# Hybrid transformer layer: sparse attention, gated recurrence and routed experts

A Trainium2 kernel in raw Bass, and a series of changes to it. Each change is traced through the code, then its result is given.

The kernel gives each engine its own instruction stream in one `nc.Block`, and orders the streams only by semaphore counts. Sync loads weight pieces through an eight-slot `ring`; the tensor engine runs the projection jobs through four rotating PSUM banks and puts index scores in `ps[4]` and `ps[5]`, while the scalar and vector engines empty the banks. The expert part loops over eight pairs of experts with 64 slots each, and repeats for up to three further rounds when an expert has more tokens. In each pair, gate and up products go to `ps[0]` and `ps[1]`, the vector engine forms `he`, the tensor engine transposes it into `ps[2]`, and the down products are spread through `ps[7]` and added into `acc`. Every reuse of these buffers is held by a count such as `s_he`, `s_ht`, `s_sp4` or `s_ac`.

## The inputs

The reference program's inputs, by name, type and shape:

~~~text
x: float32 [1, 256, 1024]
w_in: float32 [1, 1024, 5960]
conv_w: float32 [1, 4, 1024]
conv_b: float32 [1, 1024]
lru_wa: float32 [1, 16, 64, 64]
lru_ba: float32 [1, 1024]
lru_wx: float32 [1, 16, 64, 64]
lru_bx: float32 [1, 1024]
lru_lambda: float32 [1, 1024]
kv_norm: float32 [1, 256]
w_uk: float32 [1, 8, 256, 128]
w_uv: float32 [1, 8, 256, 128]
proj_rnn: float32 [1, 1024, 1024]
proj_att: float32 [1, 1024, 1024]
w_out: float32 [1, 1024, 1024]
ln1_g: float32 [1, 1024]
ln1_b: float32 [1, 1024]
w_router: float32 [1024, 16]
router_bias: float32 [16]
exp_w_gate: float32 [1, 16, 1024, 512]
exp_w_up: float32 [1, 16, 1024, 512]
exp_w_down: float32 [1, 16, 512, 1024]
ln2_g: float32 [1, 1024]
ln2_b: float32 [1, 1024]
rel_bias: float32 [32, 8]
~~~

## The kernel

This version passes the check below. Parts that the changes do not touch are left out, as marked.

~~~python
from contextlib import ExitStack
import numpy as np
import concourse.bass as bass
from concourse import mybir
F32 = mybir.dt.float32
I32 = mybir.dt.int32
U32 = mybir.dt.uint32
ALU = mybir.AluOpType
ACT = mybir.ActivationFunctionType
AX = mybir.AxisListType
P = 128
D = 1024
S = 256
KC = D // P
TT = S // P
HEADS = 8
HD = 128
RANK = 256
CC = RANK // P
IDX_HEADS = 8
IDX_DIM = 64
KEEP = 64
CONV = 4
LRU_C = 8.0
BUCKETS = 32
MAX_DIST = 128
EXPERTS = 16
GROUPS = 4
PER_GROUP = EXPERTS // GROUPS
FF = 512
FC = FF // P
ALPHA = 2.0 ** 0.25
LN_EPS = 1e-5
RMS_EPS = 1e-6
SLOTS = 64
PAIRS = EXPERTS // 2
ROUNDS = S // SLOTS
FILL = -3.0e38
TAKEN = -3.4e38
RING = 8
BANKS = 4
def mixer_pieces():
    out = [("ckv", 0), ("ckv", 1), ("kidx", 0)] + [("qidx", c) for c in range(4)]
    out += [("xr", c) for c in range(KC)] + [("g", c) for c in range(KC)]
    out += [("gr", c) for c in range(KC)] + [("ga", c) for c in range(KC)]
    out += [("uk", 0), ("uk", 1), ("uv", 0), ("uv", 1), ("q", 0), ("q", 1)]
    for h in range(HEADS):
        if h + 2 < HEADS:
            out.append(("q", h + 2))
        out.append(("pr", h))
    out += [("pa", c) for c in range(KC)] + [("wo", c) for c in range(KC)]
    return out
PIECES = mixer_pieces()
PIECE_AT = {key: i for i, key in enumerate(PIECES)}
LOADS = [(i, min(2, len(PIECES) - i)) for i in range(0, len(PIECES), 2)]
def mixer_jobs():
    out = [("ckv", 0), ("ckv", 1), ("kidx", 0)] + [("qidx", c) for c in range(4)]
    out += [(k, c) for k in ("xr", "g", "lru", "gr", "ga", "k") for c in range(KC)]
    out += [("v", i) for i in range(4)] + [("q", 0), ("q", 1)]
    for h in range(HEADS):
        if h + 2 < HEADS:
            out.append(("q", h + 2))
        out.append(("pr", h))
    return out + [("pa", c) for c in range(KC)]
JOBS = mixer_jobs()
JOB_AT = {key: j for j, key in enumerate(JOBS)}
SCORE_HEADS = [(0, 2, 4, 6), (1, 3, 5, 7), (0, 2), (1, 3), (4, 6), (5, 7)]
EARLY = (8, 11, 14, 17)
BY_DVE = {"ckv", "q", "v", "pr", "pa"}
def emptied_count(j):
    mine = JOBS[j][0] in BY_DVE
    return mine, sum((k in BY_DVE) == mine for k, _ in JOBS[:j + 1])
def jobs_to_free(i):
    kind, c = PIECES[i]
    last = {"ckv": ("ckv", 1), "uk": ("k", 4 * c + 3), "uv": ("v", 3)}.get(kind, (kind, c))
    return JOB_AT[last] + 1
def hybrid_layer(nc, x, xT, wp, w_widx, conv_w, conv_b, lru_w, lru_ba, lru_bx, lam, kvn, ln1_g, ln1_b,
                 w_router, router_bias, w_gate, w_up, w_down, ln2_g, ln2_b, rel_bias, bucket_hot, out):
    with ExitStack() as ctx:
        def sb(name, shape, dt=F32):
            return ctx.enter_context(nc.sbuf_tensor(name, shape, dt))
        def sem(name):
            return ctx.enter_context(nc.semaphore(name))
        scratch = nc.dram_tensor("bias_scratch", [HEADS, 3 * P], F32, kind="Internal").ap()
        NPAGE = 10
        pages = sb("pages", [P, NPAGE * 2048])
        A_, B_, I_, AP_, T_, XT_, S1_, S2_, R_, F_ = range(NPAGE)
        def page(i, n=1):
            return pages[:, i * 2048:(i + n) * 2048]
        def split(ap, **k):
            names = list(k)
            if len(names) == 1:
                return ap.rearrange("p (a b) -> p a b", a=k[names[0]])
            return ap.rearrange("p (a b c) -> p a b c", a=k[names[0]], b=k[names[1]])
# ... lines 95 to 115 left out
        kiT = pages[:, S1_ * 2048 + 1024:S1_ * 2048 + 1280]
        relu = split(pages[:, S2_ * 2048:S2_ * 2048 + 1024], a=2)
        gel = split(page(F_), a=KC)
        ring = sb("ring", [P, RING, 1024])
# ... lines 120 to 159 left out
        ckvT = sb("ckvT", [P, CC, S])
        wid = sb("wid", [P, TT, IDX_HEADS])
        stat = sb("stat", [P, 16])
        sc = sb("sc", [P, 3 * P])
# ... lines 164 to 176 left out
        ps = [ctx.enter_context(nc.psum_tensor(f"ps{i}", [P, 512], F32)) for i in range(8)]
# ... lines 178 to 189 left out
        s_ln2 = sem("ln2_vectors")
        s_const = sem("constants")
        s_job = sem("job_done")
        s_actE = sem("emptied_by_act")
# ... lines 194 to 224 left out
        s_std = sem("deviation")
        s_x1 = sem("x1_ready")
        s_x1Tp = sem("x1T_in_psum")
        s_x1T = sem("x1T_ready")
        s_rl = sem("router_in_psum")
        s_aff = sem("affinity")
        s_msk = sem("choice_ready")
        s_pos = sem("positions_in_psum")
        s_cnt = sem("count_ready")
        s_hot = sem("one_hot_ready")
        s_hotc = sem("gate_hot_ready")
        s_xgp = sem("gathered_in_psum")
        s_xg = sem("gathered_ready")
        s_wl = [[sem(f"w{'gud'[u]}{e}_loaded") for u in range(3)] for e in range(2)]
        s_hp = sem("hidden_in_psum")
        s_si = sem("silu_done")
        s_he = sem("hidden_ready")
        s_htp = sem("hiddenT_in_psum")
        s_ht = sem("hiddenT_ready")
        s_yp = sem("y_in_psum")
        s_ys = sem("y_ready")
        s_gp = sem("spread_in_psum")
        s_g = sem("spread_ready")
        s_sp4 = sem("spread_out_in_psum")
        s_ac = sem("accumulated")
        s_fin = sem("result_ready")
        s_out = sem("result_stored")
        s_v = sem("vector_chain")
        s_a = sem("scalar_chain")
        s_p = sem("pool_chain")
        SMALL = 14
        block = ctx.enter_context(nc.Block())
        def piece(i):
            return ring[:, i % RING, :]
        def expert_ap(u, p, e):
            src = (w_gate, w_up, w_down)[u]
            a = KC if u < 2 else FC
            return src[bass.ds(p * 2 + e, 1), :, :].rearrange("o p (a b) -> (o p) a b", a=a)
        @block.sync
        def _(sp_e):
            sp_e.dma_start(xT_sb, xT).then_inc(s_xT, 16)
            def ring_load(n):
                i, m = LOADS[n]
                if i >= RING:
                    sp_e.wait_ge(s_job, jobs_to_free(i + m - 1 - RING))
                sp_e.dma_start(ring[:, i % RING:i % RING + m, :],
                               wp[i:i + m, :, :].rearrange("a p b -> p a b")).then_inc(s_ring[n % 4], 16)
# ... lines 272 to 308 left out
            def load_pair(n, p):
                for e in range(2):
                    for u in range(3):
                        if u < 2:
                            sp_e.wait_ge(s_hp, n * 4 + (2 * e + u + 1))
                        else:
                            sp_e.wait_ge(s_yp, n * 2 + (e + 1))
                        sp_e.dma_start(ew[e][u], expert_ap(u, p, e)).then_inc(s_wl[e][u], 16)
# ... lines 317 to 329 left out
        def _(pool):
# ... lines 331 to 334 left out
            pool.memset(causal[:, :], 0.0).then_inc(s_p, 1)
            pool.memset(ones[:, :], 1.0).then_inc(s_const, 1)
            pool.wait_ge(s_p, 4)
            pool.affine_select(out=flip[:, :], in_=flip[:, :], compare_op=ALU.not_equal, fill=1.0, base=1 - P,
                               pattern=[[1, P]], channel_multiplier=1).then_inc(s_const, 1)
            pool.affine_select(out=ident[:, :], in_=ident[:, :], compare_op=ALU.not_equal, fill=1.0, base=0,
                               pattern=[[-1, P]], channel_multiplier=1).then_inc(s_const, 1)
            pool.affine_select(out=before[:, :], in_=before[:, :], compare_op=ALU.is_gt, fill=0.0, base=0,
                               pattern=[[1, P]], channel_multiplier=-1).then_inc(s_const, 1)
            pool.affine_select(out=causal[:, :], in_=causal[:, :], compare_op=ALU.is_ge, fill=FILL, base=P,
                               pattern=[[-1, S]], channel_multiplier=1).then_inc(s_const, 1)
            pool.iota(slot_no[:, :], pattern=[[1, (ROUNDS + 1) * SLOTS]], base=0, channel_multiplier=0,
                      allow_small_or_imprecise_dtypes=True).then_inc(s_const, 1)
            pool.wait_ge(s_mask, 1)
            pool.wait_ge(s_tf, 4)
            for h in range(HEADS):
                if h >= 2:
                    pool.wait_ge(s_bmu, h - 1)
                pool.tensor_tensor(bm[:, h % 2, 0:P], toep[:, h, P:S], work[:, 0:P], ALU.add)
                pool.tensor_tensor(bm[:, h % 2, P:3 * P], toep[:, h, :], work[:, P:3 * P], ALU.add).then_inc(s_bm, 1)
        @block.scalar
        def _(act):
            chain = [0]
            def link(ins):
                chain[0] += 1
                ins.then_inc(s_a, 1)
                act.wait_ge(s_a, chain[0])
            act.wait_ge(s_small, 11 * 16)
            link(act.activation(sp[:, 0, :], lam_sb, ACT.Abs))
            act.activation(sp[:, 1, :], sp[:, 0, :], ACT.Exp, scale=-1.0).then_inc(s_spe, 1)
            def job(kind, c):
                j = JOB_AT[(kind, c)]
                act.wait_ge(s_job, j + 1)
                return ps[j % BANKS]
            for t in range(TT):
                b = job("ckv", t)
                act.activation(lg[:, t, 0:RANK], b[:, 0:RANK], ACT.Square, accum_out=stat[:, t:t + 1]).then_inc(s_sq, 1)
            act.wait_ge(s_ms, 2)
            act.activation(stat[:, 4:6], stat[:, 2:4], ACT.Sqrt).then_inc(s_rms, 1)
            act.activation(kiT, job("kidx", 0)[:, 0:S], ACT.Copy).then_inc(s_actE, 1)
            for c in range(4):
                act.activation(qiT[:, c, :], job("qidx", c)[:, 0:S], ACT.Copy).then_inc(s_actE, 1)
            act.wait_ge(s_bvp, 1)
            act.activation(bvec[:, :], ps[6][0:HEADS, 0:3 * P], ACT.Copy).then_inc(s_bvec, 1)
            def x_rnn(c):
                b = job("xr", c)
                act.activation(xrnn[:, c, CONV - 1:], b[:, 0:S], ACT.Copy).then_inc(s_a, 1)
                chain[0] += 1
                act.activation(conv[:, c, :], b[:, 0:S], ACT.Identity, bias=cb[:, c:c + 1],
                               scale=cw[:, CONV - 1, c:c + 1]).then_inc(s_actE, 1)
            for g in range(6):
                act.wait_ge(s_scp, g + 1)
                if g >= 2:
                    act.wait_ge(s_racc, g - 1)
                act.activation(relu[:, g % 2, :], ps[4 + g % 2][:, :], ACT.Relu, scale=IDX_DIM ** -0.5).then_inc(s_relu, 1)
                x_rnn(g)
            x_rnn(6)
# ... lines 392 to 438 left out
                    act.activation(oT[:, h - 1, :], ps[7][:, 0:S], ACT.Copy).then_inc(s_o, 1)
            for t in range(TT):
                act.wait_ge(s_var, t + 1)
                act.activation(mv[:, t, 2:3], mv[:, t, 2:3], ACT.Sqrt).then_inc(s_std, 1)
                for k in range(2):
                    act.wait_ge(s_x1Tp, 2 * t + k + 1)
                    act.activation(x1T[:, 4 * k:4 * k + 4, t * P:(t + 1) * P], ps[4 + k][:, :].rearrange("p (a b) -> p a b", a=4),
                                   ACT.Copy).then_inc(s_x1T, 1)
                act.wait_ge(s_rl, t + 1)
                act.activation(rt[:, t, 0:EXPERTS], ps[6 + t][:, 0:EXPERTS], ACT.Sigmoid).then_inc(s_aff, 1)
            def gathered(count, k, dst):
                act.wait_ge(s_xgp, count)
                act.activation(dst[:, 4 * k:4 * k + 4, :], ps[3 + k][:, :].rearrange("p (a b) -> p a b", a=4),
                               ACT.Copy).then_inc(s_xg, 1)
            def pair(n, par):
                for e in range(2):
                    act.wait_ge(s_hp, n * 4 + (2 * e + 1))
                    act.wait_ge(s_he, n * 2 + e)
                    act.activation(silu, ps[0][0:SLOTS, :], ACT.Silu).then_inc(s_si, 1)
                    if e == 0:
                        gathered(n * 2 + 3, 0, xg[:, 1 - par])
                    act.wait_ge(s_htp, n * 2 + (e + 1))
                    act.activation(heT, ps[2][:, 0:FC * SLOTS].rearrange("p (a b) -> p a b", a=FC), ACT.Copy).then_inc(s_ht, 1)
                    if e == 0:
                        gathered(n * 2 + 4, 1, xg[:, 1 - par])
                    act.wait_ge(s_yp, n * 2 + (e + 1))
                    act.wait_ge(s_sp4, n * 4)
                    for f in range(2):
                        act.activation(ysb[64 * e:64 * e + 64, f * 512:(f + 1) * 512], ps[5 + f][64 * e:64 * e + 64, :],
                                       ACT.Copy).then_inc(s_ys, 1)
            gathered(1, 0, xg[:, 0])
            gathered(2, 1, xg[:, 0])
            with act.Fori(0, PAIRS, 2) as p:
                pair(p, 0)
                pair(p + 1, 1)
            for b in range(1, ROUNDS):
                with act.If(act.value_load(cnt_i[0:1, b:b + 1], min_val=0, max_val=1)):
                    with act.Fori(0, PAIRS, 2) as p:
                        pair(p + PAIRS * b, 0)
                        pair(p + (PAIRS * b + 1), 1)
            for t in range(TT):
                act.wait_ge(s_var, TT + t + 1)
                act.activation(mv[:, t, 2:3], mv[:, t, 2:3], ACT.Sqrt).then_inc(s_std, 1)
        @block.tensor
        def _(pe):
            def need(kind, c):
                i = PIECE_AT[(kind, c)]
                n = i // 2
                pe.wait_ge(s_ring[n % 4], 16 * (n // 4 + 1))
                return piece(i)
            def start_job(kind, c):
                j = JOB_AT[(kind, c)]
                if j >= BANKS:
                    by_dve, n = emptied_count(j - BANKS)
                    pe.wait_ge(s_dveE if by_dve else s_actE, n)
                return ps[j % BANKS]
            pe.wait_ge(s_xT, 16)
            for c in range(CC):
                w = need("ckv", c).rearrange("p (k n) -> p k n", k=KC)
                for t in range(TT):
                    for k in range(KC):
                        ins = pe.matmul(ps[t][:, c * P:(c + 1) * P], xT_sb[:, k, t * P:(t + 1) * P], w[:, k, :],
                                        start=(k == 0), stop=(k == KC - 1))
            pe.wait_ge(s_small, 11 * 16)
            for t in range(TT):
                for k in range(KC):
                    ins = pe.matmul(ps[t][:, RANK:RANK + IDX_HEADS], xT_sb[:, k, t * P:(t + 1) * P], widx_w[:, k, :],
                                    start=(k == 0), stop=(k == KC - 1))
                ins.then_inc(s_job, 1)
            def plain(kind, c, rhs, wait=None):
                w = need(kind, c)
                o = start_job(kind, c)
                if wait:
                    pe.wait_ge(*wait)
                for k in range(KC):
                    ins = pe.matmul(o[:, 0:S], w[:, k * P:(k + 1) * P], rhs[:, k, :], start=(k == 0), stop=(k == KC - 1))
                ins.then_inc(s_job, 1)
            plain("kidx", 0, xT_sb)
            for c in range(4):
                plain("qidx", c, xT_sb)
            pe.matmul(ps[6][0:HEADS, 0:3 * P], relb[:, :], bhot, start=True, stop=True).then_inc(s_bvp, 1)
            pe.wait_ge(s_actE, 5)
            def scores(g):
                if g >= 2:
                    pe.wait_ge(s_relu, g - 1)
                t = 0 if g < 2 else 1
                n = P if t == 0 else S
                for i, h in enumerate(SCORE_HEADS[g]):
                    r = 64 * (h % 2)
                    ins = pe.matmul(ps[4 + g % 2][:, i * n:(i + 1) * n], qiT[r:r + 64, h // 2, t * P:(t + 1) * P],
                                    kiT[r:r + 64, 0:n], start=True, stop=True)
                ins.then_inc(s_scp, 1)
            for c in range(KC):
                if c < 6:
                    scores(c)
                plain("xr", c, xT_sb)
            pe.wait_ge(s_const, 6)
            pe.wait_ge(s_ckv, TT)
            for c in range(CC):
                for t in range(TT):
                    ins = pe.transpose(ps[7][:, c * S + t * P:c * S + (t + 1) * P], ckv[:, t, c * P:(c + 1) * P], ident[:, :])
            ins.then_inc(s_ckvTp, 1)
            for c in range(KC):
                plain("g", c, xT_sb)
            pe.wait_ge(s_lruw, 64)
# ... lines 544 to 577 left out
            def logits(h):
                pe.wait_ge(s_dveE, emptied_count(JOB_AT[("q", h)])[1])
                pe.wait_ge(s_actE, emptied_count(JOB_AT[("k", h)])[1])
                if h >= 2:
                    pe.wait_ge(s_lm, h - 1)
                o = ps[4 + h % 2]
                pe.matmul(o[:, 0:P], q_sb[:, h, 0:P], kT[:, h, 0:P], start=True, stop=True)
                pe.matmul(o[:, P:3 * P], q_sb[:, h, P:S], kT[:, h, :], start=True, stop=True).then_inc(s_lp, 1)
            def probs_T(h):
                pe.wait_ge(s_pn, h + 1)
                if h >= 1:
                    pe.wait_ge(s_pt, h)
                for i in range(3):
                    ins = pe.transpose(ps[6][:, i * P:(i + 1) * P], lg[:, h % 2, i * P:(i + 1) * P], ident[:, :])
                ins.then_inc(s_ptp, 1)
            def values(h):
                pe.wait_ge(s_pt, h + 1)
                if h >= 1:
                    pe.wait_ge(s_o, h)
                pe.matmul(ps[7][:, 0:S], v_sb[:, 0, h * HD:(h + 1) * HD], pT[:, 0:S], start=True, stop=False)
                pe.matmul(ps[7][:, P:S], v_sb[:, 1, h * HD:(h + 1) * HD], pT[:, S:3 * P], start=False,
                          stop=True).then_inc(s_op, 1)
# ... lines 600 to 643 left out
            pe.matmul(ps[2][:, 32:48], ones[:, :], m1, start=False, stop=True).then_inc(s_pos, 1)
            def gather(k):
                for i in range(4):
                    for t in range(TT):
                        ins = pe.matmul(ps[3 + k][:, i * P:(i + 1) * P],
                                        x1[:, t, (4 * k + i) * P:(4 * k + i + 1) * P], hot[:, t, :],
                                        start=(t == 0), stop=(t == TT - 1))
                ins.then_inc(s_xgp, 1)
            def gather_next(n, k):
                pe.wait_ge(s_hot, n + 2)
                pe.wait_ge(s_xg, n * 2 + (k + 1))
                gather(k)
            def hidden(n, e, par):
                pe.wait_ge(s_xg, n * 2 + 2)
                for u in range(2):
                    pe.wait_ge(s_wl[e][u], n * 16 + 16)
                    if u == 0:
                        pe.wait_ge(s_si, n * 2 + e)
                    else:
                        pe.wait_ge(s_he, n * 2 + e)
                    for k in range(KC):
                        ins = pe.matmul(ps[u][0:SLOTS, :], xg[:, par, k, 64 * e:64 * e + 64], ew[e][u][:, k, :],
                                        start=(k == 0), stop=(k == KC - 1))
                    ins.then_inc(s_hp, 1)
            def hidden_T(n, e):
                pe.wait_ge(s_const, 6)
                pe.wait_ge(s_he, n * 2 + (e + 1))
                pe.wait_ge(s_ht, n * 2 + e)
                for f in range(FC):
                    ins = pe.transpose(ps[2][:, f * SLOTS:(f + 1) * SLOTS], he[:, f * P:(f + 1) * P],
                                       ident[0:SLOTS, 0:SLOTS])
                ins.then_inc(s_htp, 1)
            def down(n, e):
                pe.wait_ge(s_wl[e][2], n * 16 + 16)
                pe.wait_ge(s_ht, n * 2 + (e + 1))
                pe.wait_ge(s_ys, n * 4 + 2 * e)
                for f in range(2):
                    for k in range(FC):
                        ins = pe.matmul(ps[5 + f][64 * e:64 * e + 64, :], heT[:, k, :],
                                        ew[e][2][:, k, f * 512:(f + 1) * 512], start=(k == 0), stop=(k == FC - 1))
                ins.then_inc(s_yp, 1)
            def spread_T(n):
                pe.wait_ge(s_hotc, n + 1)
                pe.wait_ge(s_ac, n * 4)
                for t in range(TT):
                    ins = pe.transpose(ps[7][:, t * P:(t + 1) * P], hotc[:, t, :], ident[:, :])
                ins.then_inc(s_gp, 1)
            def spread_out(n):
                pe.wait_ge(s_g, n + 1)
                pe.wait_ge(s_ys, n * 4 + 4)
                for i in range(4):
                    t, f = i // 2, i % 2
                    pe.wait_ge(s_ac, n * 4 + i)
                    pe.matmul(ps[7][:, :], spread[:, t, :], ysb[:, f * 512:(f + 1) * 512], start=True,
                              stop=True).then_inc(s_sp4, 1)
            def pair(n, par):
                hidden(n, 0, par)
                spread_T(n)
                gather_next(n, 0)
                hidden_T(n, 0)
                gather_next(n, 1)
                down(n, 0)
                hidden(n, 1, par)
                hidden_T(n, 1)
                down(n, 1)
                spread_out(n)
            pe.wait_ge(s_hot, 1)
            gather(0)
            gather(1)
            with pe.Fori(0, PAIRS, 2) as p:
                pair(p, 0)
                pair(p + 1, 1)
            for b in range(1, ROUNDS):
                with pe.If(pe.value_load(cnt_i[0:1, b:b + 1], min_val=0, max_val=1)):
                    with pe.Fori(0, PAIRS, 2) as p:
                        pair(p + PAIRS * b, 0)
                        pair(p + (PAIRS * b + 1), 1)
        @block.vector
        def _(dve):
            chain = [0]
            def link(ins):
                chain[0] += 1
                ins.then_inc(s_v, 1)
                dve.wait_ge(s_v, chain[0])
            def job(kind, c):
                j = JOB_AT[(kind, c)]
                dve.wait_ge(s_job, j + 1)
                return ps[j % BANKS]
            link(dve.memset(xrnn[:, :, 0:CONV - 1], 0.0))
            dve.wait_ge(s_spe, 1)
            z, w, w2, h_ = sp[:, 1, :], sp[:, 2, :], sp[:, 3, :], sp[:, 4, :]
            link(dve.tensor_scalar(w, z, 2.0, None, ALU.add))
            link(dve.reciprocal(w, w))
            link(dve.tensor_tensor(w, w, z, ALU.mult))
            link(dve.tensor_tensor(w2, w, w, ALU.mult))
            link(dve.tensor_scalar(h_, w2, 1.0 / 17, 1.0 / 15, ALU.mult, ALU.add))
            for d in (13, 11, 9, 7, 5, 3, 1):
                link(dve.tensor_tensor(h_, h_, w2, ALU.mult))
                link(dve.tensor_scalar(h_, h_, 1.0 / d, None, ALU.add))
            link(dve.tensor_tensor(h_, h_, w, ALU.mult))
            link(dve.tensor_scalar(sp[:, 5, :], lam_sb, -1.0, 0.0, ALU.mult, ALU.max))
            link(dve.scalar_tensor_tensor(sp[:, 5, :], h_, 2.0, sp[:, 5, :], ALU.mult, ALU.add))
            link(dve.tensor_scalar(sp[:, 6, :], sp[:, 5, :], LRU_C, None, ALU.mult))
            dve.tensor_scalar(sp[:, 7, :], sp[:, 5, :], -LRU_C, None, ALU.mult).then_inc(s_sp, 1)
            for t in range(TT):
                dve.wait_ge(s_sq, t + 1)
                dve.tensor_scalar(stat[:, 2 + t:3 + t], stat[:, t:t + 1], 1.0 / RANK, RMS_EPS, ALU.mult,
                                  ALU.add).then_inc(s_ms, 1)
            dve.wait_ge(s_rms, 1)
            link(dve.reciprocal(stat[:, 6:8], stat[:, 4:6]))
            for t in range(TT):
                b = job("ckv", t)
                dve.tensor_scalar(ckv[:, t, :], b[:, 0:RANK], stat[:, 6 + t:7 + t], None, ALU.mult).then_inc(s_ckv, 1)
                dve.tensor_scalar(wid[:, t, :], b[:, RANK:RANK + IDX_HEADS], IDX_HEADS ** -0.5, None,
                                  ALU.mult).then_inc(s_dveE, 1)
            dve.wait_ge(s_dveE, 2)
            dve.wait_ge(s_const, 6)
            for g in range(6):
                dve.wait_ge(s_relu, g + 1)
                t = 0 if g < 2 else 1
                n = P if t == 0 else S
                o = sc[:, 0:P] if t == 0 else sc[:, P:3 * P]
                mask = causal[:, P:S] if t == 0 else causal[:, :]
                for i, h in enumerate(SCORE_HEADS[g]):
                    ins = dve.scalar_tensor_tensor(o, relu[:, g % 2, i * n:(i + 1) * n], wid[:, t, h:h + 1],
                                                   mask if h == 0 else o, ALU.mult, ALU.add)
                    if h == SCORE_HEADS[g][-1]:
                        ins.then_inc(s_racc, 1)
                        dve.wait_ge(s_racc, g + 1)
                    else:
                        link(ins)
            for t in range(TT):
                src = sc[:, 0:P] if t == 0 else sc[:, P:3 * P]
                dst = work[:, 0:P] if t == 0 else work[:, P:3 * P]
                for i in range(KEEP // 8):
                    link(dve.max(top[:, :], src))
                    link(dve.match_replace(dst, top[:, :], src, TAKEN))
                    src = dst
            link(dve.tensor_scalar(work[:, :], work[:, :], (TAKEN + FILL) / 2, -1e30, ALU.is_ge, ALU.mult))
            link(dve.tensor_tensor(work[:, 0:P], work[:, 0:P], causal[:, P:S], ALU.add))
            dve.tensor_tensor(work[:, P:3 * P], work[:, P:3 * P], causal[:, :], ALU.add).then_inc(s_mask, 1)
            def convolve(c):
                dve.wait_ge(s_actE, emptied_count(JOB_AT[("xr", c)])[1])
                for k in (2, 1, 0):
                    ins = dve.scalar_tensor_tensor(conv[:, c, :], xrnn[:, c, k:k + S], cw[:, k, c:c + 1], conv[:, c, :],
                                                   ALU.mult, ALU.add)
                    if k:
                        link(ins)
                ins.then_inc(s_conv, 1)
# ... lines 793 to 802 left out
            dve.wait_ge(s_conv, KC + 1)
            link(dve.tensor_scalar(conv_tmp, page(R_), 1.0, None, ALU.add))
            link(dve.reciprocal(conv_tmp, conv_tmp))
            dve.tensor_tensor(page(R_), page(R_), conv_tmp, ALU.mult).then_inc(s_sqa, 1)
            dve.wait_ge(s_sqo, 1)
            link(dve.tensor_tensor(page(I_), page(I_), page(R_), ALU.mult))
            for c in range(KC):
                ins = dve.tensor_tensor_scan(rr[:, c, :], aa[:, c, :], ii[:, c, :], 0.0, ALU.mult, ALU.add)
                ins.then_inc(s_v, 1)
                chain[0] += 1
# ... lines 813 to 817 left out
            def q_out(h):
                dve.tensor_scalar(q_sb[:, h, :], job("q", h)[:, 0:S], HD ** -0.5, None, ALU.mult).then_inc(s_dveE, 1)
            q_out(0)
            q_out(1)
            for h in range(HEADS):
# ... lines 823 to 827 left out
                o = ps[4 + b]
                link(dve.tensor_tensor_reduce(lg[:, b, 0:P], o[:, 0:P], bm[:, b, 0:P], 1.0, -3.0e38, ALU.add, ALU.max,
                                              hst[:, b, 0:1]))
                ins = dve.tensor_tensor_reduce(lg[:, b, P:3 * P], o[:, P:3 * P], bm[:, b, P:3 * P], 1.0, -3.0e38,
                                               ALU.add, ALU.max, hst[:, b, 1:2])
                ins.then_inc(s_bmu, 1)
                dve.wait_ge(s_bmu, h + 1)
# ... lines 835 to 842 left out
            for c in range(KC):
                link(dve.tensor_tensor(tmpm, job("pa", c)[:, 0:S], sig_a[:, c, :], ALU.mult))
                dve.tensor_tensor(merged[:, c, :], merged[:, c, :], tmpm, ALU.add).then_inc(s_dveE, 1)
                dve.wait_ge(s_dveE, emptied_count(JOB_AT[("pa", c)])[1])
            def norm(t, zt, gv, bv, count):
                for f in range(2):
                    link(dve.bn_stats(stats[:, t, f, :], zt[:, f * 512:(f + 1) * 512]))
                link(dve.bn_aggr(mv[:, t, 0:2], stats[:, t, :, :].rearrange("p a b -> p (a b)")))
                dve.tensor_scalar(mv[:, t, 2:3], mv[:, t, 1:2], LN_EPS, None, ALU.add).then_inc(s_var, 1)
                dve.wait_ge(s_std, count)
                link(dve.reciprocal(mv[:, t, 3:4], mv[:, t, 2:3]))
                link(dve.tensor_scalar(zt, zt, mv[:, t, 0:1], mv[:, t, 3:4], ALU.subtract, ALU.mult))
                link(dve.tensor_tensor(zt, zt, gv, ALU.mult))
                return dve.tensor_tensor(zt, zt, bv, ALU.add)
            big = -3.0e38
            def route(t):
                r = rt[:, t, :]
                aff, sel, cho, gat = r[:, 0:16], r[:, 16:32], r[:, 32:48], r[:, 48:64]
                dve.wait_ge(s_aff, t + 1)
                link(dve.tensor_tensor(sel, aff, rb_sb[:, :], ALU.add))
                s4 = sel.rearrange("p (g e) -> p g e", e=PER_GROUP)
                hi, lo = r[:, 64:72].rearrange("p (g e) -> p g e", e=2), r[:, 72:80].rearrange("p (g e) -> p g e", e=2)
# ... lines 865 to 872 left out
                link(dve.tensor_tensor(b4, b4, c4, ALU.max))
                link(dve.tensor_tensor(gs[:, 0:4], a4, b4, ALU.add))
                t8, i8 = r[:, 64:72], r[:, 72:80]
                link(dve.max(t8, gs))
# ... lines 877 to 879 left out
                for g in range(GROUPS):
                    ins = dve.tensor_scalar(cho[:, 4 * g:4 * g + 4], sel[:, 4 * g:4 * g + 4], gat[:, g:g + 1], None, ALU.add)
                    link(ins)
                link(dve.max(t8, cho))
                link(dve.max_index(i8.bitcast(U32), t8, cho))
                link(dve.tensor_copy(a4[:, 0:2], i8[:, 0:2].bitcast(U32)))
                link(dve.tensor_scalar(gat, slot_no[:, 0:16], a4[:, 0:1], None, ALU.is_equal))
                link(dve.scalar_tensor_tensor(cho, slot_no[:, 0:16], a4[:, 1:2], gat, ALU.is_equal, ALU.add))
                link(dve.tensor_tensor(gat, cho, aff, ALU.mult))
                link(dve.tensor_reduce(a4[:, 2:3], gat, AX.X, ALU.add))
                link(dve.reciprocal(a4[:, 3:4], a4[:, 2:3]))
                dve.tensor_scalar(gat, gat, a4[:, 3:4], None, ALU.mult).then_inc(s_msk, 1)
            dve.wait_ge(s_x, 16)
            for t in range(TT):
                dve.wait_ge(s_wo, t + 1)
                for f in range(2):
                    link(dve.scalar_tensor_tensor(x1[:, t, f * 512:(f + 1) * 512], x_sb[:, t, f * 512:(f + 1) * 512], ALPHA,
                                                  ps[2 * t + f][:, :], ALU.mult, ALU.add))
                if t == 0:
                    dve.wait_ge(s_ln1, 32)
# ... lines 900 to 906 left out
            for t in range(TT):
                link(dve.scalar_tensor_tensor(rt[:, t, 64:80], ps[2][:, 16 * t:16 * t + 16], 1.0, rt[:, t, 32:48], ALU.add,
                                              ALU.mult))
                link(dve.tensor_scalar(rt[:, t, 64:80], rt[:, t, 64:80], -1.0, None, ALU.add))
            def one_hots(p, b):
                src = slot_no[:, SLOTS * b:SLOTS * (b + 1)].unsqueeze(1).to_broadcast([P, 2, SLOTS])
                for t in range(TT):
                    ins = dve.tensor_tensor(hot[:, t, :].rearrange("p (e s) -> p e s", e=2), src,
                                            rt[:, t, bass.ds(p * 2 + 64, 2)].unsqueeze(2).to_broadcast([P, 2, SLOTS]),
                                            ALU.is_equal)
                ins.then_inc(s_hot, 1)
            def gate_hots(p):
                for t in range(TT):
                    ins = dve.tensor_tensor(hotc[:, t, :].rearrange("p (e s) -> p e s", e=2),
                                            hot[:, t, :].rearrange("p (e s) -> p e s", e=2),
                                            rt[:, t, bass.ds(p * 2 + 48, 2)].unsqueeze(2).to_broadcast([P, 2, SLOTS]),
                                            ALU.mult)
                ins.then_inc(s_hotc, 1)
            one_hots(0, 0)
            dve.wait_ge(s_hot, 1)
            gate_hots(0)
            link(dve.tensor_reduce(cnt[:, 0:1], ps[2][:, 32:48], AX.X, ALU.max))
            for b in range(1, ROUNDS):
                link(dve.tensor_scalar(cnt[:, b:b + 1], cnt[:, 0:1], float(SLOTS * b), None, ALU.is_gt))
            dve.tensor_copy(cnt_i[:, :], cnt[:, :]).then_inc(s_cnt, 1)
            def pair(n, pn, bn):
                dve.wait_ge(s_xgp, n * 2 + 2)
                one_hots(pn, bn)
                dve.wait_ge(s_gp, n + 1)
                dve.tensor_copy(spread, ps[7][:, 0:S].rearrange("p (a b) -> p a b", a=TT)).then_inc(s_g, 1)
                dve.wait_ge(s_hot, n + 2)
                gate_hots(pn)
                for e in range(2):
                    dve.wait_ge(s_hp, n * 4 + (2 * e + 2))
                    dve.wait_ge(s_si, n * 2 + (e + 1))
                    dve.wait_ge(s_htp, n * 2 + e)
                    dve.tensor_tensor(he, ps[1][0:SLOTS, :], silu, ALU.mult).then_inc(s_he, 1)
                for i in range(4):
                    t, f = i // 2, i % 2
                    dve.wait_ge(s_sp4, n * 4 + (i + 1))
                    a = acc[:, t, f * 512:(f + 1) * 512]
                    dve.tensor_tensor(a, ps[7][:, :], a, ALU.add).then_inc(s_ac, 1)
                dve.wait_ge(s_ac, n * 4 + 4)
            def all_pairs(b):
                with dve.Fori(0, PAIRS - 1) as p:
                    pair(p + PAIRS * b, p + 1, b)
                pair(PAIRS * (b + 1) - 1, 0, b + 1)
            all_pairs(0)
            dve.wait_ge(s_cnt, 1)
            for b in range(1, ROUNDS):
                with dve.If(dve.value_load(cnt_i[0:1, b:b + 1], min_val=0, max_val=1)):
                    all_pairs(b)
            dve.wait_ge(s_ln2, 32)
            for t in range(TT):
                norm(t, acc[:, t, :], ln2v[:, 0, :], ln2v[:, 1, :], TT + t + 1).then_inc(s_fin, 1)
def laid_out(a):
    a = {k: np.ascontiguousarray(v) for k, v in a.items()}
    x, w_in = a["x"][0], a["w_in"][0]
    sizes = (1024, 1024, HEADS * HD, RANK, IDX_HEADS * IDX_DIM, IDX_DIM, IDX_HEADS, D, D)
    w_xr, w_g, w_q, w_ckv, w_qi, w_ki, w_wi, w_gr, w_ga = np.split(w_in, np.cumsum(sizes)[:-1], axis=1)
    def cols(w, c):
        return w[:, c * P:(c + 1) * P].reshape(KC, P, P).transpose(1, 0, 2).reshape(P, 1024)
# ... lines 969 to 972 left out
    for kind, c in PIECES:
# ... lines 974 to 977 left out
        elif kind == "wo":
            w = a["w_out"][0][c * P:(c + 1) * P, :]
        else:
            w = cols(by_kind[kind], c)
        pieces.append(w)
    def features(v, n=KC):
        return v.reshape(n, P).T
# ... lines 985 to 1005 left out
def kernel(**inputs):
    import concourse.bacc as bacc
    from concourse.bass_utils import run_bass_kernel_spmd
    nc = bacc.Bacc("TRN2", target_bir_lowering=False, num_devices=1)
    arrays = laid_out(inputs)
    args = [nc.dram_tensor(n, v.shape, mybir.dt.from_np(v.dtype), kind="ExternalInput").ap() for n, v in arrays.items()]
    args.append(nc.dram_tensor("out", [S, D], F32, kind="ExternalOutput").ap())
    hybrid_layer(nc, *args)
    r = run_bass_kernel_spmd(nc, [arrays], core_ids=[0])
    return r.results[0]["out"].reshape(1, S, D)
~~~

## The check

Each version is built for the chip and then run in the instruction-level simulator with its race detector on. The run must end, and the outputs must be finite and agree with the reference within bounds. A version can fail by a data race (a PSUM bank conflict among them), a semaphore race, a deadlock, NaN or inf, wrong values, a read of memory that it has not written, or a refusal by the build. The simulator fills memory that was never written with NaN and refuses most reads of bytes that still belong to an earlier tile.

## Change 1, to the kernel above

~~~diff
--- before.py
+++ after.py
@@ -239,6 +239,7 @@
         s_hp = sem("hidden_in_psum")
         s_si = sem("silu_done")
         s_he = sem("hidden_ready")
+        s_turn = sem("hidden_may_be_transposed")
         s_htp = sem("hiddenT_in_psum")
         s_ht = sem("hiddenT_ready")
         s_yp = sem("y_in_psum")
@@ -359,6 +360,8 @@
                 chain[0] += 1
                 ins.then_inc(s_a, 1)
                 act.wait_ge(s_a, chain[0])
+            for free in (s_si, s_ht, s_ys):
+                act.sem_inc(free, 1)
             act.wait_ge(s_small, 11 * 16)
             link(act.activation(sp[:, 0, :], lam_sb, ACT.Abs))
             act.activation(sp[:, 1, :], sp[:, 0, :], ACT.Exp, scale=-1.0).then_inc(s_spe, 1)
@@ -453,16 +456,16 @@
             def pair(n, par):
                 for e in range(2):
                     act.wait_ge(s_hp, n * 4 + (2 * e + 1))
-                    act.wait_ge(s_he, n * 2 + e)
+                    act.wait_ge(s_he, n * 2 + (e + 1))
                     act.activation(silu, ps[0][0:SLOTS, :], ACT.Silu).then_inc(s_si, 1)
                     if e == 0:
                         gathered(n * 2 + 3, 0, xg[:, 1 - par])
-                    act.wait_ge(s_htp, n * 2 + (e + 1))
+                    act.wait_ge(s_htp, n * 2 + (e + 2))
                     act.activation(heT, ps[2][:, 0:FC * SLOTS].rearrange("p (a b) -> p a b", a=FC), ACT.Copy).then_inc(s_ht, 1)
                     if e == 0:
                         gathered(n * 2 + 4, 1, xg[:, 1 - par])
                     act.wait_ge(s_yp, n * 2 + (e + 1))
-                    act.wait_ge(s_sp4, n * 4)
+                    act.wait_ge(s_sp4, n * 4 + 1)
                     for f in range(2):
                         act.activation(ysb[64 * e:64 * e + 64, f * 512:(f + 1) * 512], ps[5 + f][64 * e:64 * e + 64, :],
                                        ACT.Copy).then_inc(s_ys, 1)
@@ -492,6 +495,8 @@
                     by_dve, n = emptied_count(j - BANKS)
                     pe.wait_ge(s_dveE if by_dve else s_actE, n)
                 return ps[j % BANKS]
+            for free in (s_htp, s_sp4):
+                pe.sem_inc(free, 1)
             pe.wait_ge(s_xT, 16)
             for c in range(CC):
                 w = need("ckv", c).rearrange("p (k n) -> p k n", k=KC)
@@ -658,25 +663,25 @@
                 for u in range(2):
                     pe.wait_ge(s_wl[e][u], n * 16 + 16)
                     if u == 0:
-                        pe.wait_ge(s_si, n * 2 + e)
+                        pe.wait_ge(s_si, n * 2 + (e + 1))
                     else:
-                        pe.wait_ge(s_he, n * 2 + e)
+                        pe.wait_ge(s_he, n * 2 + (e + 1))
                     for k in range(KC):
                         ins = pe.matmul(ps[u][0:SLOTS, :], xg[:, par, k, 64 * e:64 * e + 64], ew[e][u][:, k, :],
                                         start=(k == 0), stop=(k == KC - 1))
                     ins.then_inc(s_hp, 1)
             def hidden_T(n, e):
-                pe.wait_ge(s_const, 6)
-                pe.wait_ge(s_he, n * 2 + (e + 1))
-                pe.wait_ge(s_ht, n * 2 + e)
+                pe.wait_ge(s_he, n * 2 + (e + 2))
+                pe.wait_ge(s_ht, n * 2 + (e + 1))
+                pe.sem_inc(s_turn, 1)
                 for f in range(FC):
                     ins = pe.transpose(ps[2][:, f * SLOTS:(f + 1) * SLOTS], he[:, f * P:(f + 1) * P],
                                        ident[0:SLOTS, 0:SLOTS])
                 ins.then_inc(s_htp, 1)
             def down(n, e):
                 pe.wait_ge(s_wl[e][2], n * 16 + 16)
-                pe.wait_ge(s_ht, n * 2 + (e + 1))
-                pe.wait_ge(s_ys, n * 4 + 2 * e)
+                pe.wait_ge(s_ht, n * 2 + (e + 2))
+                pe.wait_ge(s_ys, n * 4 + (2 * e + 1))
                 for f in range(2):
                     for k in range(FC):
                         ins = pe.matmul(ps[5 + f][64 * e:64 * e + 64, :], heT[:, k, :],
@@ -684,16 +689,16 @@
                 ins.then_inc(s_yp, 1)
             def spread_T(n):
                 pe.wait_ge(s_hotc, n + 1)
-                pe.wait_ge(s_ac, n * 4)
+                pe.wait_ge(s_ac, n * 4 + 1)
                 for t in range(TT):
                     ins = pe.transpose(ps[7][:, t * P:(t + 1) * P], hotc[:, t, :], ident[:, :])
                 ins.then_inc(s_gp, 1)
             def spread_out(n):
                 pe.wait_ge(s_g, n + 1)
-                pe.wait_ge(s_ys, n * 4 + 4)
+                pe.wait_ge(s_ys, n * 4 + 5)
                 for i in range(4):
                     t, f = i // 2, i % 2
-                    pe.wait_ge(s_ac, n * 4 + i)
+                    pe.wait_ge(s_ac, n * 4 + (i + 1))
                     pe.matmul(ps[7][:, :], spread[:, t, :], ysb[:, f * 512:(f + 1) * 512], start=True,
                               stop=True).then_inc(s_sp4, 1)
             def pair(n, par):
@@ -729,6 +734,8 @@
                 j = JOB_AT[(kind, c)]
                 dve.wait_ge(s_job, j + 1)
                 return ps[j % BANKS]
+            for free in (s_he, s_ac):
+                dve.sem_inc(free, 1)
             link(dve.memset(xrnn[:, :, 0:CONV - 1], 0.0))
             dve.wait_ge(s_spe, 1)
             z, w, w2, h_ = sp[:, 1, :], sp[:, 2, :], sp[:, 3, :], sp[:, 4, :]
~~~

The change starts seven semaphores at one through `sem_inc`, raises waits on them in the scalar and tensor blocks, adds `s_turn` and drops the `s_const` wait in `hidden_T`. Two things are to be checked: whether the vector block's `pair` reads `silu` and `ps[7]` only after the writes its `s_si` and `s_sp4` waits stand for, and whether `ident` is complete when `hidden_T` reads it.

`act.sem_inc` puts `s_si` at 1 before any `Silu`. In the vector block's `pair` the wait is still `dve.wait_ge(s_si, n * 2 + (e + 1))`, which is 1 for `n = 0`, `e = 0`. The other two waits in that loop are `s_hp` at 2 and `s_htp` at 0, and the earlier waits of `pair`, on `s_xgp`, `s_gp` and `s_hot`, need no `Silu`. `hidden(0, 0)` reaches 2 on `s_hp` without any `Silu`, since its own `s_si` and `s_he` waits ask for 1 and both start at 1. So the product into `he` may read `silu` while the scalar engine is still writing it.

`s_sp4` has the same fault: it starts at 1, and `dve.wait_ge(s_sp4, n * 4 + (i + 1))` asks for 1 at `i = 0`, before any matmul of `spread_out`. That read of `ps[7]` stands after both products into `he` in the vector stream, so the `silu` read is met first.

`ident` is safe. The tensor stream passes `pe.wait_ge(s_const, 6)` before the `ckv` transposes, long before `hidden_T`, and that is the count the dropped line asked for.

The first product of the first pair races with its `Silu`.

Verdict: it fails with a data race.

Result: the version failed with a data race.

~~~text
RaceCondition: Single-core race (core 0)
READ(ring) without proper synchronization with prior op WRITE(ring) which is Activation instruction #145, but this READ is only synchronized with Activation instructions through #144.
Prior Instruction I-724 : ACT Activation wait:S[hidden_ready]>=R[Activation_tmp_721] out=[dt.float32@ring_set+2048:[[8192, 64], [1, 512]]] in=[dt.float32@ps0_set:[[512, 64], [1, 512]], 0, 1, 0] func=ActivationFunctionType.Silu  update:S[silu_done]++1
Current Instruction I-3959 : DVE TensorTensor wait:S[hiddenT_in_psum]>=R[DVE_tmp_3908] out=[dt.float32@ring_set+2560:[[8192, 64], [1, 512]]] in=[dt.float32@ps1_set:[[512, 64], [1, 512]], dt.float32@ring_set+2048:[[8192, 64], [1, 512]]] op=AluOpType.mult  update:S[hidden_ready]++1
~~~

## Change 2, to the kernel above

~~~diff
--- before.py
+++ after.py
@@ -666,7 +666,6 @@
                                         start=(k == 0), stop=(k == KC - 1))
                     ins.then_inc(s_hp, 1)
             def hidden_T(n, e):
-                pe.wait_ge(s_const, 6)
                 pe.wait_ge(s_he, n * 2 + (e + 1))
                 pe.wait_ge(s_ht, n * 2 + e)
                 for f in range(FC):
~~~

The change removes the wait for `s_const` to reach 6 from the start of `hidden_T`. Two things are to be checked: whether an earlier wait in the tensor engine's own stream already guarantees that `ident` is complete before `hidden_T` reads it, and whether the remaining waits on `s_he` and `s_ht` order every access to `he` and `ps[2]` around the transposes.

The tensor stream has another `pe.wait_ge(s_const, 6)`, after the `xr` jobs and before the `ckv` transposes, which read `ident` themselves. It stands outside every loop and branch, ahead of the expert part. No printed line lowers `s_const`, so the deleted wait asked for a count already reached. The pool block's six printed increments include the `affine_select` that completes `ident`, and no printed line writes `ident` afterwards.

`hidden_T(n, e)` waits for `s_he` at `n * 2 + (e + 1)`, so product number 2n+e+1 has filled `he`. The next product waits for `s_htp` at 2n+e+1, which the last of these four transposes raises, so `he` is not overwritten under them. For `ps[2]`, `s_ht` at `n * 2 + e` means every earlier copy into `heT` has read the bank, and the scalar copy waits for `s_htp` at 2n+e+1 before it reads. On the first trip, the vector engine's `link`ed read of `ps[2][:, 32:48]` precedes the first `he` product, so `s_he` at 1 covers it too.

Verdict: it passes the check.

Result: the version passed the check.

## Change 3, on top of change 2

~~~diff
--- before.py
+++ after.py
@@ -239,6 +239,7 @@
         s_hp = sem("hidden_in_psum")
         s_si = sem("silu_done")
         s_he = sem("hidden_ready")
+        s_turn = sem("hidden_may_be_transposed")
         s_htp = sem("hiddenT_in_psum")
         s_ht = sem("hiddenT_ready")
         s_yp = sem("y_in_psum")
@@ -359,6 +360,8 @@
                 chain[0] += 1
                 ins.then_inc(s_a, 1)
                 act.wait_ge(s_a, chain[0])
+            for free in (s_si, s_ht, s_ys):
+                act.sem_inc(free, 1)
             act.wait_ge(s_small, 11 * 16)
             link(act.activation(sp[:, 0, :], lam_sb, ACT.Abs))
             act.activation(sp[:, 1, :], sp[:, 0, :], ACT.Exp, scale=-1.0).then_inc(s_spe, 1)
@@ -453,16 +456,16 @@
             def pair(n, par):
                 for e in range(2):
                     act.wait_ge(s_hp, n * 4 + (2 * e + 1))
-                    act.wait_ge(s_he, n * 2 + e)
+                    act.wait_ge(s_he, n * 2 + (e + 1))
                     act.activation(silu, ps[0][0:SLOTS, :], ACT.Silu).then_inc(s_si, 1)
                     if e == 0:
                         gathered(n * 2 + 3, 0, xg[:, 1 - par])
-                    act.wait_ge(s_htp, n * 2 + (e + 1))
+                    act.wait_ge(s_htp, n * 2 + (e + 2))
                     act.activation(heT, ps[2][:, 0:FC * SLOTS].rearrange("p (a b) -> p a b", a=FC), ACT.Copy).then_inc(s_ht, 1)
                     if e == 0:
                         gathered(n * 2 + 4, 1, xg[:, 1 - par])
                     act.wait_ge(s_yp, n * 2 + (e + 1))
-                    act.wait_ge(s_sp4, n * 4)
+                    act.wait_ge(s_sp4, n * 4 + 1)
                     for f in range(2):
                         act.activation(ysb[64 * e:64 * e + 64, f * 512:(f + 1) * 512], ps[5 + f][64 * e:64 * e + 64, :],
                                        ACT.Copy).then_inc(s_ys, 1)
@@ -492,6 +495,8 @@
                     by_dve, n = emptied_count(j - BANKS)
                     pe.wait_ge(s_dveE if by_dve else s_actE, n)
                 return ps[j % BANKS]
+            for free in (s_htp, s_sp4):
+                pe.sem_inc(free, 1)
             pe.wait_ge(s_xT, 16)
             for c in range(CC):
                 w = need("ckv", c).rearrange("p (k n) -> p k n", k=KC)
@@ -658,24 +663,25 @@
                 for u in range(2):
                     pe.wait_ge(s_wl[e][u], n * 16 + 16)
                     if u == 0:
-                        pe.wait_ge(s_si, n * 2 + e)
+                        pe.wait_ge(s_si, n * 2 + (e + 1))
                     else:
-                        pe.wait_ge(s_he, n * 2 + e)
+                        pe.wait_ge(s_he, n * 2 + (e + 1))
                     for k in range(KC):
                         ins = pe.matmul(ps[u][0:SLOTS, :], xg[:, par, k, 64 * e:64 * e + 64], ew[e][u][:, k, :],
                                         start=(k == 0), stop=(k == KC - 1))
                     ins.then_inc(s_hp, 1)
             def hidden_T(n, e):
-                pe.wait_ge(s_he, n * 2 + (e + 1))
-                pe.wait_ge(s_ht, n * 2 + e)
+                pe.wait_ge(s_he, n * 2 + (e + 2))
+                pe.wait_ge(s_ht, n * 2 + (e + 1))
+                pe.sem_inc(s_turn, 1)
                 for f in range(FC):
                     ins = pe.transpose(ps[2][:, f * SLOTS:(f + 1) * SLOTS], he[:, f * P:(f + 1) * P],
                                        ident[0:SLOTS, 0:SLOTS])
                 ins.then_inc(s_htp, 1)
             def down(n, e):
                 pe.wait_ge(s_wl[e][2], n * 16 + 16)
-                pe.wait_ge(s_ht, n * 2 + (e + 1))
-                pe.wait_ge(s_ys, n * 4 + 2 * e)
+                pe.wait_ge(s_ht, n * 2 + (e + 2))
+                pe.wait_ge(s_ys, n * 4 + (2 * e + 1))
                 for f in range(2):
                     for k in range(FC):
                         ins = pe.matmul(ps[5 + f][64 * e:64 * e + 64, :], heT[:, k, :],
@@ -689,10 +695,10 @@
                 ins.then_inc(s_gp, 1)
             def spread_out(n):
                 pe.wait_ge(s_g, n + 1)
-                pe.wait_ge(s_ys, n * 4 + 4)
+                pe.wait_ge(s_ys, n * 4 + 5)
                 for i in range(4):
                     t, f = i // 2, i % 2
-                    pe.wait_ge(s_ac, n * 4 + i)
+                    pe.wait_ge(s_ac, n * 4 + (i + 1))
                     pe.matmul(ps[7][:, :], spread[:, t, :], ysb[:, f * 512:(f + 1) * 512], start=True,
                               stop=True).then_inc(s_sp4, 1)
             def pair(n, par):
@@ -728,6 +734,8 @@
                 j = JOB_AT[(kind, c)]
                 dve.wait_ge(s_job, j + 1)
                 return ps[j % BANKS]
+            for free in (s_he, s_ac):
+                dve.sem_inc(free, 1)
             link(dve.memset(xrnn[:, :, 0:CONV - 1], 0.0))
             dve.wait_ge(s_spe, 1)
             z, w, w2, h_ = sp[:, 1, :], sp[:, 2, :], sp[:, 3, :], sp[:, 4, :]
@@ -937,15 +945,15 @@
                 gate_hots(pn)
                 for e in range(2):
                     dve.wait_ge(s_hp, n * 4 + (2 * e + 2))
-                    dve.wait_ge(s_si, n * 2 + (e + 1))
-                    dve.wait_ge(s_htp, n * 2 + e)
+                    dve.wait_ge(s_si, n * 2 + (e + 2))
+                    dve.wait_ge(s_htp, n * 2 + (e + 1))
                     dve.tensor_tensor(he, ps[1][0:SLOTS, :], silu, ALU.mult).then_inc(s_he, 1)
                 for i in range(4):
                     t, f = i // 2, i % 2
-                    dve.wait_ge(s_sp4, n * 4 + (i + 1))
+                    dve.wait_ge(s_sp4, n * 4 + (i + 2))
                     a = acc[:, t, f * 512:(f + 1) * 512]
                     dve.tensor_tensor(a, ps[7][:, :], a, ALU.add).then_inc(s_ac, 1)
-                dve.wait_ge(s_ac, n * 4 + 4)
+                dve.wait_ge(s_ac, n * 4 + 5)
             def all_pairs(b):
                 with dve.Fori(0, PAIRS - 1) as p:
                     pair(p + PAIRS * b, p + 1, b)
~~~

The change starts seven semaphores at one through `sem_inc`, raises waits on them in the scalar, tensor and vector blocks, and adds the counter `s_turn`. Two things are to be checked: whether the `s_ac` wait in `spread_T` holds its transposes until the previous pair's last accumulation has read `ps[7]`, and whether the vector block's `pair` writes `he` only after the previous transposes have read it.

`dve.sem_inc` puts `s_ac` at 1, and each pair's accumulations add 4. `spread_T` still has `pe.wait_ge(s_ac, n * 4)`. For `n = 1` that asks for 4, which is the start plus three accumulations of pair 0. `spread_out(0)` had already waited for 4 before its fourth matmul. The fourth accumulation, `t = 1`, `f = 1`, reads all of `ps[7]` after that matmul and is not counted.

No other tensor wait covers it. `hidden(1, 0)` asks `s_si` and `s_he` for 3, which pair 0's two experts supply earlier, and `s_hotc` at 2 comes from a `gate_hots` that precedes the accumulations. So the transposes into `ps[7][:, t * P:(t + 1) * P]` may run beside that vector read. The Trainium skill, page "PSUM — Partial Sum Buffer", calls a tensor write and a vector read of one bank and quadrant at once a collision.

For `he`, the vector wait is `s_htp` at `n * 2 + (e + 1)`: the start plus all 2n+e earlier transpose groups, so that place holds. The bank of `ps[7]` does not.

Verdict: it fails with a data race.

Result: the version failed with a data race.

~~~text
PsumBankConflict: PSUM bank conflict (core 0): PE WRITE(ps7) and the earlier DVE READ(ps7) both use PSUM bank 7, partitions 0-31, and nothing orders them: the earlier instruction is DVE instruction #321 and engine PE is only synchronized with DVE instructions through #320. Two engines may not access one 2048-byte PSUM bank within the same 32-partition quadrant at the same time, reads included and whether or not their bytes overlap (here partitions 0-127 on DVE and 0-127 on PE): the bank is one single-ported RAM per partition and the hardware does not arbitrate. On trn2 the NEFF runs to completion and NRT reports TRAINIUM_NC_ERROR_TYPE_PSUM_COLLISION (NRT_EXEC_COMPLETED_WITH_ERR, code 1004), a colliding read can return corrupted data and a colliding Activation or DVE write is mostly dropped; measured for every pairing of a PE write, an Activation read or write and a DVE read or write in one block, clean across quadrants and across banks. Order the two with a semaphore wait, or put them on different banks. (neuron-cc's scheduler fences such pairs, in a pass concourse does not run; Tile serializes the accesses to each PSUM bank.)
[cut]
~~~

## Change 4, on top of change 2

~~~diff
--- before.py
+++ after.py
@@ -239,6 +239,7 @@
         s_hp = sem("hidden_in_psum")
         s_si = sem("silu_done")
         s_he = sem("hidden_ready")
+        s_turn = sem("hidden_may_be_transposed")
         s_htp = sem("hiddenT_in_psum")
         s_ht = sem("hiddenT_ready")
         s_yp = sem("y_in_psum")
@@ -359,6 +360,8 @@
                 chain[0] += 1
                 ins.then_inc(s_a, 1)
                 act.wait_ge(s_a, chain[0])
+            for free in (s_si, s_ht, s_ys):
+                act.sem_inc(free, 1)
             act.wait_ge(s_small, 11 * 16)
             link(act.activation(sp[:, 0, :], lam_sb, ACT.Abs))
             act.activation(sp[:, 1, :], sp[:, 0, :], ACT.Exp, scale=-1.0).then_inc(s_spe, 1)
@@ -453,16 +456,16 @@
             def pair(n, par):
                 for e in range(2):
                     act.wait_ge(s_hp, n * 4 + (2 * e + 1))
-                    act.wait_ge(s_he, n * 2 + e)
+                    act.wait_ge(s_he, n * 2 + (e + 1))
                     act.activation(silu, ps[0][0:SLOTS, :], ACT.Silu).then_inc(s_si, 1)
                     if e == 0:
                         gathered(n * 2 + 3, 0, xg[:, 1 - par])
-                    act.wait_ge(s_htp, n * 2 + (e + 1))
+                    act.wait_ge(s_htp, n * 2 + (e + 2))
                     act.activation(heT, ps[2][:, 0:FC * SLOTS].rearrange("p (a b) -> p a b", a=FC), ACT.Copy).then_inc(s_ht, 1)
                     if e == 0:
                         gathered(n * 2 + 4, 1, xg[:, 1 - par])
                     act.wait_ge(s_yp, n * 2 + (e + 1))
-                    act.wait_ge(s_sp4, n * 4)
+                    act.wait_ge(s_sp4, n * 4 + 1)
                     for f in range(2):
                         act.activation(ysb[64 * e:64 * e + 64, f * 512:(f + 1) * 512], ps[5 + f][64 * e:64 * e + 64, :],
                                        ACT.Copy).then_inc(s_ys, 1)
@@ -492,6 +495,8 @@
                     by_dve, n = emptied_count(j - BANKS)
                     pe.wait_ge(s_dveE if by_dve else s_actE, n)
                 return ps[j % BANKS]
+            for free in (s_htp, s_sp4):
+                pe.sem_inc(free, 1)
             pe.wait_ge(s_xT, 16)
             for c in range(CC):
                 w = need("ckv", c).rearrange("p (k n) -> p k n", k=KC)
@@ -658,24 +663,25 @@
                 for u in range(2):
                     pe.wait_ge(s_wl[e][u], n * 16 + 16)
                     if u == 0:
-                        pe.wait_ge(s_si, n * 2 + e)
+                        pe.wait_ge(s_si, n * 2 + (e + 1))
                     else:
-                        pe.wait_ge(s_he, n * 2 + e)
+                        pe.wait_ge(s_he, n * 2 + (e + 1))
                     for k in range(KC):
                         ins = pe.matmul(ps[u][0:SLOTS, :], xg[:, par, k, 64 * e:64 * e + 64], ew[e][u][:, k, :],
                                         start=(k == 0), stop=(k == KC - 1))
                     ins.then_inc(s_hp, 1)
             def hidden_T(n, e):
-                pe.wait_ge(s_he, n * 2 + (e + 1))
-                pe.wait_ge(s_ht, n * 2 + e)
+                pe.wait_ge(s_he, n * 2 + (e + 2))
+                pe.wait_ge(s_ht, n * 2 + (e + 1))
+                pe.sem_inc(s_turn, 1)
                 for f in range(FC):
                     ins = pe.transpose(ps[2][:, f * SLOTS:(f + 1) * SLOTS], he[:, f * P:(f + 1) * P],
                                        ident[0:SLOTS, 0:SLOTS])
                 ins.then_inc(s_htp, 1)
             def down(n, e):
                 pe.wait_ge(s_wl[e][2], n * 16 + 16)
-                pe.wait_ge(s_ht, n * 2 + (e + 1))
-                pe.wait_ge(s_ys, n * 4 + 2 * e)
+                pe.wait_ge(s_ht, n * 2 + (e + 2))
+                pe.wait_ge(s_ys, n * 4 + (2 * e + 1))
                 for f in range(2):
                     for k in range(FC):
                         ins = pe.matmul(ps[5 + f][64 * e:64 * e + 64, :], heT[:, k, :],
@@ -683,16 +689,16 @@
                 ins.then_inc(s_yp, 1)
             def spread_T(n):
                 pe.wait_ge(s_hotc, n + 1)
-                pe.wait_ge(s_ac, n * 4)
+                pe.wait_ge(s_ac, n * 4 + 1)
                 for t in range(TT):
                     ins = pe.transpose(ps[7][:, t * P:(t + 1) * P], hotc[:, t, :], ident[:, :])
                 ins.then_inc(s_gp, 1)
             def spread_out(n):
                 pe.wait_ge(s_g, n + 1)
-                pe.wait_ge(s_ys, n * 4 + 4)
+                pe.wait_ge(s_ys, n * 4 + 5)
                 for i in range(4):
                     t, f = i // 2, i % 2
-                    pe.wait_ge(s_ac, n * 4 + i)
+                    pe.wait_ge(s_ac, n * 4 + (i + 1))
                     pe.matmul(ps[7][:, :], spread[:, t, :], ysb[:, f * 512:(f + 1) * 512], start=True,
                               stop=True).then_inc(s_sp4, 1)
             def pair(n, par):
@@ -728,6 +734,8 @@
                 j = JOB_AT[(kind, c)]
                 dve.wait_ge(s_job, j + 1)
                 return ps[j % BANKS]
+            for free in (s_he, s_ac):
+                dve.sem_inc(free, 1)
             link(dve.memset(xrnn[:, :, 0:CONV - 1], 0.0))
             dve.wait_ge(s_spe, 1)
             z, w, w2, h_ = sp[:, 1, :], sp[:, 2, :], sp[:, 3, :], sp[:, 4, :]
@@ -937,15 +945,15 @@
                 gate_hots(pn)
                 for e in range(2):
                     dve.wait_ge(s_hp, n * 4 + (2 * e + 2))
-                    dve.wait_ge(s_si, n * 2 + (e + 1))
-                    dve.wait_ge(s_htp, n * 2 + e)
+                    dve.wait_ge(s_si, n * 2 + (e + 2))
+                    dve.wait_ge(s_htp, n * 2 + (e + 1))
                     dve.tensor_tensor(he, ps[1][0:SLOTS, :], silu, ALU.mult).then_inc(s_he, 1)
                 for i in range(4):
                     t, f = i // 2, i % 2
-                    dve.wait_ge(s_sp4, n * 4 + (i + 1))
+                    dve.wait_ge(s_sp4, n * 4 + (i + 2))
                     a = acc[:, t, f * 512:(f + 1) * 512]
                     dve.tensor_tensor(a, ps[7][:, :], a, ALU.add).then_inc(s_ac, 1)
-                dve.wait_ge(s_ac, n * 4 + 4)
+                dve.wait_ge(s_ac, n * 4 + 5)
             def all_pairs(b):
                 with dve.Fori(0, PAIRS - 1) as p:
                     pair(p + PAIRS * b, p + 1, b)
~~~

The change starts seven semaphores at one through `sem_inc`, raises waits on them in the scalar, tensor and vector blocks, and adds the counter `s_turn`. Two things are to be checked: whether every wait on those seven semaphores, in `spread_T` and both `pair` consumers included, allows for the starting one, and whether each `sem_inc` on them takes effect once, before any increment the loops count.

Sixteen printed waits use the seven semaphores, and each now asks for one more than in the version it starts from. The scalar block has three: `s_he`, `s_htp` and `s_sp4`. The tensor block has nine: two each in `hidden`, `hidden_T`, `down` and `spread_out`, and one in `spread_T`. There `n * 4 + 1` on `s_ac` is the start plus all 4n earlier accumulations, so `ps[7]` has been read. The vector block has four: `s_si` at `n * 2 + (e + 2)`, `s_htp` at `n * 2 + (e + 1)`, `s_sp4` at `n * 4 + (i + 2)` and the closing `s_ac` at `n * 4 + 5`. Subtracting the start leaves the same counts of real events as before.

Each `sem_inc` on the seven stands at the head of its block, outside `Fori` and `If`, so it runs once; nothing waits ahead of it. The loops raise `s_si`, `s_ht`, `s_ys` from the scalar engine, `s_htp`, `s_sp4` from the tensor engine and `s_he`, `s_ac` from the vector engine, the engines that start them. Further waits lie between the start and the loops. No printed line waits on `s_turn`.

Verdict: it passes the check.

Result: the version passed the check.

## Change 5, to the kernel above

~~~diff
--- before.py
+++ after.py
@@ -462,7 +462,7 @@
                     if e == 0:
                         gathered(n * 2 + 4, 1, xg[:, 1 - par])
                     act.wait_ge(s_yp, n * 2 + (e + 1))
-                    act.wait_ge(s_sp4, n * 4)
+                    act.wait_ge(s_sp4, n * 4 + 1)
                     for f in range(2):
                         act.activation(ysb[64 * e:64 * e + 64, f * 512:(f + 1) * 512], ps[5 + f][64 * e:64 * e + 64, :],
                                        ACT.Copy).then_inc(s_ys, 1)
@@ -492,6 +492,8 @@
                     by_dve, n = emptied_count(j - BANKS)
                     pe.wait_ge(s_dveE if by_dve else s_actE, n)
                 return ps[j % BANKS]
+            for free in (s_htp, s_sp4):
+                pe.sem_inc(free, 1)
             pe.wait_ge(s_xT, 16)
             for c in range(CC):
                 w = need("ckv", c).rearrange("p (k n) -> p k n", k=KC)
~~~

The change starts `s_htp` and `s_sp4` at one through `pe.sem_inc` and raises the scalar block's `s_sp4` wait by one. Two things are to be checked: whether the scalar block's `s_htp` wait holds the copy into `heT` until the current transposes have filled `ps[2]`, and whether the vector block's `s_sp4` wait holds each accumulation until its matmul has filled `ps[7]`.

`pe.sem_inc` puts `s_htp` at 1, and the scalar block's `pair` still has `act.wait_ge(s_htp, n * 2 + (e + 1))`, which is 1 for `n = 0`, `e = 0`. The start alone satisfies it. Just before, `gathered(n * 2 + 3, 0, xg[:, 1 - par])` waits for `s_xgp` at 3, which `gather_next(0, 0)` raises. In the tensor stream that call stands ahead of `hidden_T(0, 0)`, whose four transposes fill `ps[2][:, 0:256]` after waiting for `s_he`. So the copy into `heT` is ordered after the gather but not after any transpose, and it may read `ps[2]` before or during those writes.

`s_sp4` also starts at 1, and the vector block's `n * 4 + (i + 1)` is 1 at `i = 0`, so the first accumulation may read `ps[7]` before its matmul. This second fault is met later. That accumulation follows the `e = 1` product, which needs `s_hp` at 4; `hidden(0, 1)` stands behind `down(0, 0)`, which waits for `s_ht` at 1, the copy itself.

The copy into `heT` therefore races on bank `ps[2]` in the first pair.

Verdict: it fails with a data race.

Result: the version failed with a data race.

~~~text
PsumBankConflict: PSUM bank conflict (core 0): Activation READ(ps2) and the earlier PE WRITE(ps2) both use PSUM bank 2, partitions 0-31, and nothing orders them: the earlier instruction is PE instruction #772 and engine Activation is only synchronized with PE instructions through #768. Two engines may not access one 2048-byte PSUM bank within the same 32-partition quadrant at the same time, reads included and whether or not their bytes overlap (here partitions 0-127 on PE and 0-127 on Activation): the bank is one single-ported RAM per partition and the hardware does not arbitrate. On trn2 the NEFF runs to completion and NRT reports TRAINIUM_NC_ERROR_TYPE_PSUM_COLLISION (NRT_EXEC_COMPLETED_WITH_ERR, code 1004), a colliding read can return corrupted data and a colliding Activation or DVE write is mostly dropped; measured for every pairing of a PE write, an Activation read or write and a DVE read or write in one block, clean across quadrants and across banks. Order the two with a semaphore wait, or put them on different banks. (neuron-cc's scheduler fences such pairs, in a pass concourse does not run; Tile serializes the accesses to each PSUM bank.)
[cut]
~~~

## Change 6, on top of change 4

~~~diff
--- before.py
+++ after.py
@@ -663,9 +663,9 @@
                 for u in range(2):
                     pe.wait_ge(s_wl[e][u], n * 16 + 16)
                     if u == 0:
-                        pe.wait_ge(s_si, n * 2 + (e + 1))
+                        pe.wait_ge(s_si, n * 2 + e)
                     else:
-                        pe.wait_ge(s_he, n * 2 + (e + 1))
+                        pe.wait_ge(s_he, n * 2 + e)
                     for k in range(KC):
                         ins = pe.matmul(ps[u][0:SLOTS, :], xg[:, par, k, 64 * e:64 * e + 64], ew[e][u][:, k, :],
                                         start=(k == 0), stop=(k == KC - 1))
~~~

The change lowers by one the `s_si` and `s_he` counts that `hidden` waits for before its gate and up matmuls. Two things are to be checked: whether the previous expert's `Silu` has always read `ps[0]` before the `u == 0` matmuls overwrite it, and whether the vector product into `he` has always read `ps[1]` before the `u == 1` matmuls overwrite it.

`s_si` starts at 1, so `n * 2 + e` in `hidden` covers only 2n+e-1 `Silu`s and no longer the previous expert's. `hidden_T` stands between two `hidden` calls. Before `hidden(n, 1)`, `hidden_T(n, 0)` waits for `s_he` at `n * 2 + 2`, which is 2n+1 products into `he`; the last of them waited for `s_si` at `n * 2 + 2`, which is 2n+1 `Silu`s. Before `hidden(n, 0)` with n at least 1, `hidden_T(n - 1, 1)` waits for 2n+1, which is 2n products and so 2n `Silu`s. The Trainium skill, page "TensorE: Matmul & The Clock Gate", says that matmuls start in program order, so every earlier read of `ps[0]` is over.

The product into `he` is itself the reader of `ps[1]`, and its completion raises `s_he`. The same `hidden_T` waits count 2n+1 or 2n of them, which is every earlier expert, before the `u == 1` matmuls. For `n = 0`, the `x1` reads of both banks are `link`ed ahead of `one_hots(0, 0)`, and the tensor engine waits for `s_hot` at 1.

Verdict: it passes the check.

Result: the version passed the check.
